# A change to a kernel

A Trainium2 kernel in Tile for eight cores. Each change is traced through the code before it is run; then its result is given, and at the end why.

## The inputs

From the reference program:

~~~python
D_MODEL = 1024
BATCH = 1
SEQ = 4096
DEPTH = 1
N_META = 16
RET_HEADS = 4
RET_WIDTH = D_MODEL // 2
RET_DV = RET_WIDTH // RET_HEADS
RET_DK = RET_DV // 2
RET_QK_WIDTH = RET_HEADS * RET_DK
CHUNK = 128
ROPE_BASE = 10000.0
POOL_WINDOWS = (2, 4, 8, 16)
POOL_GROUPS = len(POOL_WINDOWS)
POOL_WIDTH = D_MODEL // 2
POOL_CH = POOL_WIDTH // POOL_GROUPS
MIX_WIDTH = RET_WIDTH + POOL_WIDTH
IN_COLS = 2 * RET_QK_WIDTH + 2 * RET_WIDTH + POOL_WIDTH
N_GROUPS = 4
EXPERTS_PER_GROUP = 8
N_EXPERTS = N_GROUPS * EXPERTS_PER_GROUP
D_EXPERT = D_MODEL // 2
TOP_K = 2
MOE_BLOCK = 128
LN_EPS = 1e-5
GN_EPS = 1e-6
ALPHA = (2 * DEPTH) ** 0.25
BETA = (8 * DEPTH) ** -0.25
kernel_name = 'hybrid_retention_pool_hmoe'
_drawn_inputs = setup_float32
def setup_float32(seed: int = 0) -> dict:
    key = jax.random.key(0)
    ks = jax.random.split(key, 22)
    def nrm(k, shape, scale):
        return jax.random.normal(k, shape, jnp.float32) * scale
    return {
        'x': nrm(ks[0], (BATCH, SEQ, D_MODEL), 1.0),
        'meta_tokens': nrm(ks[1], (N_META, D_MODEL), 1.0),
        'ln_emb_g': 1.0 + nrm(ks[2], (D_MODEL,), 0.02),
        'ln_emb_b': nrm(ks[3], (D_MODEL,), 0.02),
        'w_in': nrm(ks[4], (DEPTH, D_MODEL, IN_COLS), D_MODEL ** -0.5),
        'pool_w': nrm(ks[5], (DEPTH, POOL_GROUPS, POOL_CH, POOL_CH), POOL_CH ** -0.5),
        'pool_b': nrm(ks[6], (DEPTH, POOL_GROUPS, POOL_CH), 0.01),
        'pool_scale': 1.0 + nrm(ks[7], (DEPTH, POOL_WIDTH), 0.02),
        'w_out': nrm(ks[8], (DEPTH, MIX_WIDTH, D_MODEL), BETA * MIX_WIDTH ** -0.5),
        'ln1_g': 1.0 + nrm(ks[9], (DEPTH, D_MODEL), 0.02),
        'ln1_b': nrm(ks[10], (DEPTH, D_MODEL), 0.02),
        'router_group_w': nrm(ks[11], (DEPTH, D_MODEL, N_GROUPS), D_MODEL ** -0.5),
        'router_group_b': nrm(ks[12], (DEPTH, N_GROUPS), 0.01),
        'router_expert_w': nrm(ks[13], (DEPTH, D_MODEL, N_EXPERTS), D_MODEL ** -0.5),
        'router_expert_b': nrm(ks[14], (DEPTH, N_EXPERTS), 0.01),
        'expert_w_gate': nrm(ks[15], (DEPTH, N_EXPERTS, D_MODEL, D_EXPERT), D_MODEL ** -0.5),
        'expert_w_up': nrm(ks[16], (DEPTH, N_EXPERTS, D_MODEL, D_EXPERT), D_MODEL ** -0.5),
        'expert_w_down': nrm(ks[17], (DEPTH, N_EXPERTS, D_EXPERT, D_MODEL), BETA * D_EXPERT ** -0.5),
        'ln2_g': 1.0 + nrm(ks[18], (DEPTH, D_MODEL), 0.02),
        'ln2_b': nrm(ks[19], (DEPTH, D_MODEL), 0.02),
    }
def setup_float32(seed=0):
    import zlib
    import numpy as np
    out = dict(_drawn_inputs(seed))
    spreads = {}
    factors = {'meta_tokens': 14.487,
     'pool_b': 7.91,
     'pool_scale': 5.467,
     'router_group_b': 19.037,
     'router_expert_b': 19.616,
     'ln2_g': 8.426,
     'ln2_b': 8.266,
     'ln_emb_b': 3.491}
    for name, (base, spread) in spreads.items():
        noise = np.random.default_rng([zlib.crc32(name.encode()), seed]).standard_normal(out[name].shape)
        drawn = base * np.exp(spread * noise) if base else spread * noise
        out[name] = __import__('jax').numpy.asarray(drawn.astype(out[name].dtype))
    for name, factor in factors.items():
        out[name] = (out[name] * factor).astype(out[name].dtype)
    return out
def setup_inputs():
    return {k: jnp.asarray(v).astype(jnp.bfloat16) for k, v in setup_float32(0).items()}
~~~

## The kernel

This version passes the check below. Parts that the changes do not touch are left out, as marked.

~~~python
import contextlib
import numpy as np
import ml_dtypes
import concourse.bass as bass
import concourse.tile as tile
from concourse import mybir
from concourse.libnrt import TRN2_NUM_CORES_PER_NODE as NODE, PhysicalAddress, get_dma_mask_from_physical, logical_to_physical_core_id
F32 = mybir.dt.float32
BF = mybir.dt.bfloat16
ALU = mybir.AluOpType
AF = mybir.ActivationFunctionType
AX = mybir.AxisListType
G8 = [list(range(8))]
P = 128
# ... lines 15 to 21 stand in the diff
NU = 11
NPOOL = 9
I32 = mybir.dt.int32
SAME = all(logical_to_physical_core_id(c, 0, trn_type="TRN2") == logical_to_physical_core_id(c, 1, trn_type="TRN2") for c in range(NODE))
ALPHA = 2.0 ** 0.25
# ... lines 27 to 29 left out
def _consts():
    c = {}
    h = np.arange(4)
    gam = 1.0 - 2.0 ** (-5.0 - h)
    inv = 10000.0 ** (-np.arange(32, dtype=np.float64) / 32)
    pos = np.arange(4112, dtype=np.float64)
    ang = (pos[:, None] * inv[None, :].astype(np.float32).astype(np.float64))
    cos, sin = np.cos(ang), np.sin(ang)
    cosf = np.concatenate([cos, cos], 1)
    sinf = np.concatenate([-sin, sin], 1)
# ... lines 40 to 42 left out
    dec = np.concatenate([dq, dk], 1)
    full = np.stack([cosf[:, None, :] * dec[:, :, None], sinf[:, None, :] * dec[:, :, None]], 1)
    full = full.reshape(4112, 2, 512)
    c["rope"] = full[16:].reshape(4096, 1024).astype(NPBF)
    ext = np.zeros((32, 2, 256))
    ext[:16] = full[:16, :, 256:]
    c["rope_ext"] = ext.reshape(32, 512).astype(NPBF)
    wst = np.zeros((8, 128, 9, 2))
# ... lines 51 to 57 left out
    g128 = np.zeros((8, 128, 2))
# ... lines 59 to 61 left out
    em = np.zeros((8, 128, 2))
# ... lines 63 to 65 left out
    def rows(a):
        return np.broadcast_to(np.asarray(a, np.float64)[None, None, :], (8, 128, len(a)))
    mine = np.arange(8.0)[:, None] + 8.0 * np.arange(4)[None, :]
    c["percore"] = np.concatenate([
        wst.reshape(8, 128, 18), g128, em,
# ... lines 71 to 76 stand in the diff
    for g, w in enumerate((2, 4, 8, 16)):
        for ii in range(128):
            for back in range(w):
                j = ii - back
# ... lines 81 to 87 left out
    m = np.zeros((128, 6, 128))
    jj, i2 = np.meshgrid(np.arange(128), np.arange(128), indexing="ij")
    m[:, 0] = (i2 >= jj)
    m[:, 1] = np.eye(128)
# ... lines 92 to 94 left out
    m[:, 5, 0:32] = np.arange(128)[:, None]
    m[:, 5, 32:64] = np.arange(32)[None, :]
# ... lines 97 to 100 left out
def load_early(k):
    nc, cp, sp = k.nc, k.cpool, k.nc.sync
    cs = _consts()
    k.dram = {n: nc.inline_tensor(v, name="c_" + n) for n, v in cs.items()}
    pid, x = k.pid, k.ins["x"]
    k.m128 = cp.tile([P, 6, 128], BF, name="m128")
# ... lines 107 to 124 stand in the diff
    sp.dma_start(out=k.xt[2][:], in_=x[0, bass.ds(pid * 512 + 256, 128), :])
    load_rope(0)
    sp.dma_start(out=k.xt[3][:], in_=x[0, bass.ds(pid * 512 + 384, 128), :])
    load_rope(1)
    sp.dma_start(out=k.w_in[:, :, 512:1024], in_=wi[:, :, 512:1024])
    load_rope(2)
    load_rope(3)
    k.xa = k.big.tile([32, D], BF, name="xa", offset=81 * 1024)
    k.xb = k.big.tile([32, D], BF, name="xb", offset=83 * 1024)
    for half in range(2):
        sp.dma_start(out=k.xa[16 * half:16 * half + 16], in_=x[0, bass.ds(k.hbase, 16), :])
        sp.dma_start(out=k.xb[16 * half:16 * half + 16], in_=k.ins["meta_tokens"][:, :])
    k.rope_ext = k.big.tile([32, 2, 256], BF, name="rope_ext", offset=91 * 1024)
    sp.dma_start(out=k.rope_ext[:], in_=k.dram["rope_ext"][:, :].rearrange("p (a b) -> p a b", a=2))
# ... lines 139 to 144 stand in the diff
    sp.dma_start(out=k.pool_w[:], in_=k.ins["pool_w"][0].rearrange("g c d -> c g d"))
    sp.dma_start(out=k.w_in[:, :, 1024:1536], in_=wi[:, :, 1024:1536])
    k.w_out = k.apool.tile([P, 8, D], BF, name="w_out")
    sp.dma_start(out=k.w_out[:], in_=k.ins["w_out"][0].rearrange("(k p) c -> p k c", p=128))
    k.bc = {}
    for n in ("ln1_g", "ln1_b"):
        k.bc[n] = cp.tile([P, D], BF, name="bc_" + n)
        sp.dma_start(out=k.bc[n][:], in_=k.ins[n][0].partition_broadcast(128))
    k.rw = k.apool.tile([P, 8, 36], BF, name="rw")
    sp.dma_start(out=k.rw[:, :, 32:36], in_=k.ins["router_group_w"][0].rearrange("(k p) c -> p k c", p=128))
    sp.dma_start(out=k.rw[:, :, 0:32], in_=k.ins["router_expert_w"][0].rearrange("(k p) c -> p k c", p=128))
    k.rb = k.apool.tile([P, 36], BF, name="rb")
    sp.dma_start(out=k.rb[:, 32:36], in_=k.ins["router_group_b"][0].partition_broadcast(128))
# ... lines 158 to 164 stand in the diff
    for g in range(4):
        nc.sync.dma_start(out=t_[:, g * kk:(g + 1) * kk], in_=k.ins[name][0, bass.ds(k.pid + 8 * g, 1)].rearrange("e (k p) c -> p (e k) c", p=128))
    return t_
def rstd(k, mv_mean, mv_var, n, w, eps, scale=1.0, name="rs"):
    nc = k.nc
    rs = k.small.tile([P, 2, w], F32, name=name)
    nc.gpsimd.tensor_scalar(rs[:n, 0], mv_var, scale * scale, eps * scale * scale, ALU.mult, ALU.add)
    nc.gpsimd.tensor_tensor(rs[:n, 0], rs[:n, 0], k.mhalf[:n, 0:w], ALU.pow)
    nc.vector.scalar_tensor_tensor(rs[:n, 1], mv_mean, -1.0, rs[:n, 0], ALU.mult, ALU.mult)
    return rs[:, 0], rs[:, 1]
def stats(k, parts, n=P):
    nc = k.nc
    st = k.small.tile([P, 2, 6], F32, name="st")
    for j in range(2):
        nc.vector.bn_stats(out=st[:n, j], in_=parts[j])
    mv = k.small.tile([P, 2], F32, name="mv")
    nc.vector.bn_aggr(out=mv[:n], in_=st[:n].rearrange("p a b -> p (a b)"))
    return mv
def embed_norm(k, src, n):
    nc = k.nc
    mv = stats(k, [src[:, 0:512], src[:, 512:1024]], n)
    rs, nmr = rstd(k, mv[:n, 0:1], mv[:n, 1:2], n, 1, 1e-5)
    xn = k.work.tile([P, D], BF, name="xn")
    nc.vector.tensor_scalar(xn[:n], src, rs[:n], nmr[:n], ALU.mult, ALU.add)
    return xn
def embed_T(k, xn, n, hT, off):
    nc = k.nc
    pt = k.ptr.tile([P, 8, 128], BF, name="tr")
    for j in range(8):
        nc.tensor.transpose(pt[:, j, :n], xn[:n, j * 128:(j + 1) * 128], k.ident[:n, :n])
    for j in range(8):
        if j % 2:
            nc.vector.tensor_scalar(hT[:, j, off:off + n], pt[:, j, :n], k.cols[:, j:j + 1], k.cols[:, 8 + j:9 + j], ALU.mult, ALU.add)
        else:
            nc.scalar.activation(hT[:, j, off:off + n], pt[:, j, :n], AF.Identity, bias=k.cols[:, 8 + j:9 + j], scale=k.cols[:, j:j + 1])
def proj(k, hT, off, n, a, b):
    nc = k.nc
    ps = k.pmm.tile([P, 512], F32, name="mm")
    for j in range(8):
        nc.tensor.matmul(ps[:n, :b - a], lhsT=hT[:, j, off:off + n], rhs=k.w_in[:, j, a:b], start=(j == 0), stop=(j == 7))
    return ps
def rope(k, ps, n, nh, tab, out, i):
# ... lines 207 to 209 left out
    nc.vector.tensor_tensor(a[:n, :w], ps[:n, :w], tab[:, 0, :], ALU.mult)
    pv = ps[:n, :w].rearrange("p (h s d) -> p h s d", s=2, d=32)
# ... lines 212 to 216 left out
def kv_state(k, kt, vt, n):
    nc = k.nc
    kv = k.pmm.tile([P, 512], F32, name="mm")
# ... lines 220 to 223 left out
def phase_a(k):
    nc, ap, cp, pc = k.nc, k.apool, k.cpool, k.percore
    def early(name, shape, kb, dt=BF):
        return k.big.tile(shape, dt, name=name, offset=int(kb * 1024))
# ... lines 228 to 230 left out
    locb = early("locb", [P, 2, 128], 80)
    loc = [early(f"loc{t}", [P, 2, 128], 85 + t, F32) for t in range(T - 2)]
    k.ra = [early(f"ra{i}", [P, 512], 87 + i) for i in range(2)]
    k.rb_ = [early(f"rb{i}", [P, 512], 89 + i) for i in range(2)]
# ... lines 235 to 241 stand in the diff
    sg = [ap.tile([P, 512], BF, name=f"sg{t}") for t in range(T)]
    kvg = [ap.tile([P, 2, 128], F32, name=f"kvg{t}") for t in range(T)]
    qz = [ap.tile([P, 2, 2, 128], BF, name=f"qz{t}") for t in range(T)]
# ... lines 245 to 251 stand in the diff
    nc.vector.memset(k.lg[:, :, 36:40], -1.0e30)
    g128 = [pc[:, 18 + pr:19 + pr] for pr in range(2)]
    def cols(a, b):
        pt = k.ptr.tile([P, 8, 128], BF, name="tr")
        nc.tensor.transpose(pt[:, 0, :b - a], (k.rows2 if a else k.rows)[:], k.ident[:b - a, :b - a])
        nc.vector.tensor_copy(k.cols[:, a:b], pt[:, 0, :b - a])
    def do_qk(t):
        rope(k, proj(k, hT, t * 128, P, 0, 512), P, 8, k.rope[t], qk[t][:], t)
    def do_v(t):
        nc.scalar.copy(v[t][:], proj(k, hT, t * 128, P, 512, 1024)[:])
    def do_kv(t):
        kv = kv_state(k, qk[t][:, 256:512], v[t], P)
        for pr in range(2):
            nc.scalar.mul(kvg[t][:, pr], kv[:, pr * 128:pr * 128 + 128], g128[pr])
        if t:
            prev = kvg[0] if t == 1 else loc[t - 2]
            for pr in range(2):
                out = locb[:, pr] if t == T - 1 else loc[t - 1][:, pr]
                nc.vector.scalar_tensor_tensor(out, prev[:, pr], g128[pr], kvg[t][:, pr], ALU.mult, ALU.add)
    cols(0, 16)
# ... lines 272 to 284 left out
    nc.vector.tensor_scalar(k.xb[:], k.xb[:], pc[:32, 21:22], None, ALU.mult)
    nc.vector.scalar_tensor_tensor(k.xa[:], k.xa[:], pc[:32, 20:21], k.xb[:], ALU.mult, ALU.add)
# ... lines 287 to 300 left out
    nc.scalar.copy(ve[:], proj(k, hTe, 0, 32, 512, 1024)[:32])
    def qkT(t):
        pt = k.ptr.tile([P, 8, 128], BF, name="tr")
        for j in range(4):
            nc.tensor.transpose(pt[:, j], qk[t][:, j * 128:j * 128 + 128], k.ident)
        nc.vector.tensor_copy(kT[t][:], pt[:, 2:4])
        nc.scalar.copy(qz[t][0:64, :, 0], pt[0:64, 0:2])
        nc.vector.tensor_copy(qz[t][64:128, :, 1], pt[64:128, 0:2])
    def scores(t):
        sc = k.pmm.tile([P, 512], F32, name="mm")
        for pr in range(2):
            nc.tensor.matmul(sc[:, pr * 256:pr * 256 + 256], lhsT=kT[t][:, pr], rhs=qz[t][:, pr].rearrange("p a b -> p (a b)"), start=True, stop=True)
        nc.vector.tensor_tensor(sT[t][:], sc[:].rearrange("p (h i) -> p h i", h=4), k.causal.unsqueeze(1).broadcast_to([P, 4, 128]), ALU.mult)
    def do_u(t):
        nc.scalar.copy(u[t][:], proj(k, hT, t * 128, P, 1536, 2048)[:])
    def do_gate(t):
        nc.scalar.activation(sg[t][:], proj(k, hT, t * 128, P, 1024, 1536)[:], AF.Silu)
    def pool1(t):
        pp = k.pmm.tile([P, 512], F32, name="mm")
# ... lines 320 to 326 left out
        nc.scalar.copy(pT[t % 2][:], pp[:])
    def pool2(t):
        p2 = k.pmm.tile([P, 512], F32, name="mm")
        for g in range(4):
# ... lines 331 to 339 stand in the diff
    qkT(1)
    do_u(0)
    scores(1)
    qkT(2)
# ... lines 344 to 353 stand in the diff
    pool1(0)
    do_u(3)
    pool1(1)
    pool2(0)
    do_gate(0)
    pool1(2)
    pool2(1)
# ... lines 361 to 368 stand in the diff
    nc.vector.tensor_copy(Rb[0][:], Rf[0][:])
    do_gate(2)
    pool2(3)
    def ret_out(t):
        ro = k.pmm.tile([P, 512], F32, name="mm")
# ... lines 374 to 377 left out
        if t < T - 1:
            a, b = Rf[t % 2], Rf[(t + 1) % 2]
            for pr in range(2):
                nc.vector.scalar_tensor_tensor(b[:, pr], a[:, pr], g128[pr], kvg[t][:, pr], ALU.mult, ALU.add)
            nc.vector.tensor_copy(Rb[t + 1][:], b[:])
        return ro
    def group_norm(t, ro):
        st = k.small.tile([P, 4, 6], F32, name="gst")
        mv = k.small.tile([P, 4, 2], F32, name="gmv")
        for h in range(4):
            nc.vector.bn_stats(out=st[:, h], in_=ro[:, h * 128:h * 128 + 128])
            nc.vector.bn_aggr(out=mv[:, h], in_=st[:, h])
        rs, nmr = rstd(k, mv[:, :, 0], mv[:, :, 1], P, 4, 1e-6, scale=ALPHA, name="grs")
        rn = k.work.tile([P, 512], BF, name="rn")
        for h in range(4):
            hs = slice(h * 128, h * 128 + 128)
            nc.scalar.activation(rn[:, hs], ro[:, hs], AF.Identity, bias=nmr[:, h:h + 1], scale=rs[:, h:h + 1])
        nc.vector.tensor_tensor(rn[:], rn[:], sg[t][:], ALU.mult)
        return rn
    def ret_T(t, rn):
        pt = k.ptr.tile([P, 8, 128], BF, name="tr")
        for h in range(4):
            nc.tensor.transpose(pt[:, h], rn[:, h * 128:h * 128 + 128], k.ident)
        nc.scalar.copy(mixT[:, 0:4, t * 128:t * 128 + 128], pt[:, 0:4])
    def out_proj(t):
        ts = slice(t * 128, t * 128 + 128)
        po = []
        for j in range(2):
            p_ = k.pmm.tile([P, 512], F32, name="mm")
            for i, kk in enumerate((4, 5, 6, 7, 0, 1, 2, 3)):
                nc.tensor.matmul(p_[:], lhsT=mixT[:, kk, ts], rhs=k.w_out[:, kk, j * 512:j * 512 + 512], start=(i == 0), stop=False)
            for kk in range(4):
                nc.tensor.matmul(p_[:, kk * 128:kk * 128 + 128], lhsT=hT[:, 4 * j + kk, ts], rhs=k.ident, start=False, stop=(kk == 3))
# ... lines 411 to 432 stand in the diff
    k.wd = load_expert(k, "expert_w_down", 0, 4)
    for n in ("ln2_g", "ln2_b"):
        k.bc[n] = k.cpool.tile([P, D], BF, name="bc_" + n)
        nc.sync.dma_start(out=k.bc[n][:], in_=k.ins[n][0].partition_broadcast(128))
    rn0 = group_norm(0, ro)
    ro1 = ret_out(1)
    ret_T(0, rn0)
    po0 = out_proj(0)
    rn1 = group_norm(1, ro1)
# ... lines 442 to 467 stand in the diff
    for j in range(2):
        js = slice(j * 512, j * 512 + 512)
# ... lines 470 to 478 stand in the diff
    nc.vector.tensor_copy(gif[:], gi[:, 0:1])
    off = k.small.tile([P, 4], F32, name="goff")
    nc.vector.tensor_scalar(off[:], k.i36[:, 0:4], gif[:], -1.0e30, ALU.not_equal, ALU.mult)
    msk = k.small.tile([P, 32], F32, name="emsk")
    nc.vector.tensor_tensor(msk[:].rearrange("p (g e) -> p g e", g=4), lg[:, t, 0:32].rearrange("p (g e) -> p g e", g=4), off[:].unsqueeze(2).broadcast_to([P, 4, 8]), ALU.add)
    nc.vector.max_with_indices(k.em[:, t], k.ei[:, t], msk[:])
    nc.vector.tensor_copy(k.pay[:, t], k.ei[:, t, 0:2])
def weights(k):
    nc, mp = k.nc, k.mpool
    d = mp.tile([P, T, 4], F32, name="gd")
    nc.vector.tensor_tensor(d[:], k.lg[:, :, 32:36], k.gm[:, :, 0:1].broadcast_to([P, T, 4]), ALU.subtract)
    th = mp.tile([P, T, 4], F32, name="gth")
    nc.scalar.activation(th[:], d[:], AF.Tanh, scale=0.5)
# ... lines 492 to 494 left out
    nc.scalar.activation(t2[:], dd[:], AF.Tanh, scale=0.5)
# ... lines 496 to 500 left out
    nc.vector.tensor_reduce(gs[:], th[:], AX.X, ALU.add)
# ... lines 502 to 506 left out
    nc.vector.tensor_tensor(k.w12[:], k.w12[:], gp[:].unsqueeze(2).broadcast_to([P, T, 2]), ALU.mult)
def route(k):
    nc, mp = k.nc, k.mpool
    pt = k.ptr.tile([P, 8, 128], BF, name="tr")
    nc.tensor.transpose(pt[:8, 0], k.pay[:].rearrange("p a b -> p (a b)"), k.ident)
    payT = mp.tile([8, 128], BF, name="payT")
    nc.vector.tensor_copy(payT[:], pt[:8, 0])
    every = k.every_r
# ... lines 515 to 518 left out
    cc.wait_inc(cc.sems[2], k.h1_inc, acquire=[k.h1all[:, :]])
    weights(k)
    sinc = mp.tile([P, 129], F32, name="sinc")
    nc.vector.memset(sinc[:, 0:1], 0.0)
# ... lines 523 to 529 stand in the diff
    mine = k.mine.unsqueeze(2).broadcast_to([P, 4, 32])
    nc.vector.tensor_tensor(MA[:, 0:4], E[:, 0:1].broadcast_to([P, 4, 32]), mine, ALU.is_equal)
    nc.vector.tensor_tensor(M2[:], E[:, 1:2].broadcast_to([P, 4, 32]), mine, ALU.is_equal)
    nc.vector.tensor_tensor(MA[:, 0:4], MA[:, 0:4], M2[:], ALU.add)
    MAf = MA[:].rearrange("p a b -> p (a b)")
    ps = k.pmm.tile([P, 512], F32, name="mm")
    nc.tensor.matmul(ps[:, 256:384], lhsT=k.ones, rhs=MAf[:, 0:128], start=True, stop=True)
    nc.tensor.matmul(ps[:, 0:128], lhsT=k.tri, rhs=MAf[:, 0:128], start=True, stop=True)
# ... lines 538 to 540 left out
    nc.vector.tensor_tensor_scan(sinc[:, 1:129], k.onesf, ps[:, 256:384], 0.0, ALU.mult, ALU.add)
# ... lines 542 to 545 left out
    nc.vector.tensor_tensor(sl[:], sinc[:, 0:128].rearrange("p (a b) -> p a b", a=4), ps[:, 0:128].rearrange("p (a b) -> p a b", a=4), ALU.add)
# ... lines 547 to 553 left out
    nc.vector.tensor_tensor(sl[:], sl[:], adj[:].unsqueeze(2).broadcast_to([P, 4, 32]), ALU.add)
# ... lines 555 to 558 left out
    slot = mp.tile([P, 32], F32, name="slot")
# ... lines 560 to 569 left out
def owner_side(k):
    nc, mp = k.nc, k.mpool
    i8 = k.i36[:, 0:8]
    oi = mp.tile([P, T, 2], I32, name="oi")
    nc.vector.tensor_copy(oi[:], k.ei[:, :, 0:2])
    nc.vector.tensor_scalar(oi[:], oi[:], 7, None, ALU.bitwise_and)
    eif = mp.tile([P, T, 2], F32, name="eif")
    nc.vector.tensor_copy(eif[:], oi[:])
    O = mp.tile([P, 2, T, 8], BF, name="O")
    for j in range(2):
# ... lines 580 to 585 stand in the diff
    tm = mp.tile([P, T, 8], F32, name="rtm")
    rd = mp.tile([P, 2, T], F32, name="rrd")
    for j in range(2):
        nc.vector.tensor_tensor(tm[:], O[:, j], ps[:, 0:32].rearrange("p (a b) -> p a b", a=T), ALU.mult)
        nc.vector.tensor_reduce(recv[:, j], tm[:], AX.X, ALU.add)
    ej = eif[:].rearrange("p t j -> p j t")
    nc.vector.tensor_scalar(rd[:], recv[:], float(CAP), None, ALU.is_ge)
    nc.vector.scalar_tensor_tensor(recv[:], ej, float(CAP), recv[:], ALU.mult, ALU.add)
    ov = mp.tile([P, 2, T], F32, name="rov")
    nc.vector.tensor_scalar(ov[:], ej, float(OVER - CAP), 7.0 * CAP, ALU.mult, ALU.add)
    nc.vector.tensor_tensor(rd[:], rd[:], ov[:], ALU.mult)
    k.recv_i = mp.tile([P, 2, T], I32, name="recv_i")
    nc.vector.tensor_tensor(k.recv_i[:], recv[:], rd[:], ALU.add)
    k.dg = mp.tile([P, T, 2, 128], BF, name="dg")
    for t in range(T):
        for j in range(2):
            nc.gpsimd.tensor_scalar(k.dg[:, t, j], k.ident, k.w12[:, t, j:j + 1], 1.0 / ALPHA, ALU.mult, ALU.mult)
def block_groups(k):
    nc, mp, nb = k.nc, k.mpool, k.nb
# ... lines 605 to 611 left out
def finish_route(k):
    nc, mp, MA = k.nc, k.mpool, k.MA
    pr = k.pmm.tile([P, 512], F32, name="mm")
    nc.tensor.matmul(pr[:, 0:32], lhsT=k.tri, rhs=MA[:, 4], start=True, stop=True)
    rr = mp.tile([P, 32], F32, name="rr")
    r1 = mp.tile([P, 32], F32, name="rr1")
    nc.vector.tensor_scalar(r1[:], pr[:, 0:32], float(CAP), None, ALU.is_ge)
    nc.vector.tensor_tensor(rr[:], pr[:, 0:32], k.own_base, ALU.add)
    nc.vector.tensor_tensor(r1[:], r1[:], k.own_over, ALU.mult)
    nc.vector.tensor_tensor(rr[:], rr[:], r1[:], ALU.add)
    rri = mp.tile([P, 32], I32, name="rri")
    nc.vector.tensor_scalar(rri[:], rr[:], 1.0, None, ALU.add)
    rhl = mp.tile([P, 2, 32], I32, name="rhl")
    nc.vector.tensor_scalar(rhl[:, 0], rri[:], 5, None, ALU.arith_shift_right)
    nc.vector.tensor_scalar(rhl[:, 1], rri[:], 31, None, ALU.bitwise_and)
    k.V = mp.tile([P, 2, 32], BF, name="V")
    nc.vector.tensor_copy(k.V[:], rhl[:])
# ... lines 629 to 656 stand in the diff
    def step(i):
        nc.tensor.matmul(psv, lhsT=lo[:, i], rhs=rhs[:, :, i], start=(i == 0), stop=(i == 31))
    return step, psv
def lists(k, b0):
# ... lines 661 to 667 stand in the diff
    for i in range(32):
        step(i)
    L = mp.tile([P, 2, NB], F32, name="L")
    nc.vector.tensor_copy(L[:], psv)
    tok = mp.tile([P, NB], I32, name=f"tok{b0}")
    nc.vector.scalar_tensor_tensor(tok[:], L[:, 1], 128.0, L[:, 0], ALU.mult, ALU.add)
    return tok, oh
def ret_lists(k, oh, b0):
    nc, mp = k.nc, k.mpool
    step, psv = list_of(k, oh, k.lo, (k.V[:, 0], k.V[:, 1]), "ret")
    for i in range(32):
        step(i)
    L = mp.tile([P, 2, NB], F32, name="L2")
    nc.vector.tensor_copy(L[:], psv)
    nc.vector.tensor_scalar(L[:, 1], L[:, 1], -1.0, None, ALU.add)
    ret = mp.tile([P, NB], I32, name=f"ret{b0}")
    nc.vector.scalar_tensor_tensor(ret[:], L[:, 0], 32.0, L[:, 1], ALU.mult, ALU.add)
    return ret
def gather(k, tok, b, name="xg", bufs=3):
    nc = k.nc
    xg = k.mwork.tile([P, D], BF, name=name, bufs=bufs)
    nc.gpsimd.indirect_dma_start(out=xg[:], out_offset=None, in_=k.h1all[:, :], in_offset=bass.IndirectOffsetOnAxis(ap=tok[:, b:b + 1], axis=0))
    return xg
def run_blocks(k, b0, bs, tok, ret, xg, ahead, hooks=()):
    nc, wk = k.nc, k.mwork
    def xT_of(xg):
        pt = k.ptr.tile([P, 8, 128], BF, name="tr")
        for j in range(8):
            nc.tensor.transpose(pt[:, j], xg[:, j * 128:j * 128 + 128], k.ident)
        xT = wk.tile([P, 8, 128], BF, name="xT")
        nc.vector.tensor_copy(xT[:], pt[:])
        return xT
    def half(xT, w, eg):
        ps = k.pmm.tile([P, 512], F32, name="mm")
        for j in range(8):
            nc.tensor.matmul(ps[:], lhsT=xT[:, j], rhs=w[:, bass.ds(eg * 8 + j, 1)], start=(j == 0), stop=(j == 7))
        return ps
    def aT_of(a):
        pt = k.ptr.tile([P, 8, 128], BF, name="tr")
        for j in range(4):
            nc.tensor.transpose(pt[:, j], a[:, j * 128:j * 128 + 128], k.ident)
        aT = wk.tile([P, 4, 128], BF, name="aT")
        nc.vector.tensor_copy(aT[:], pt[:, 0:4])
        return aT
    def down(aT, b, eg):
        y = wk.tile([P, D], BF, name="y", bufs=3)
        for h in range(2):
            py = k.pmm.tile([P, 512], F32, name="mm")
            for j in range(4):
                nc.tensor.matmul(py[:], lhsT=aT[:, j], rhs=k.wd[:, bass.ds(eg * 4 + j, 1), h * 512:h * 512 + 512], start=(j == 0), stop=(j == 3))
            (nc.scalar.copy if h else nc.vector.tensor_copy)(y[:, h * 512:h * 512 + 512], py[:])
        nc.gpsimd.indirect_dma_start(out=k.sendb[:, :], out_offset=bass.IndirectOffsetOnAxis(ap=ret[0][:, b:b + 1], axis=0), in_=y[:], in_offset=None, oob_is_err=False)
    todo = [b for b in (*bs, *ahead) if b not in xg]
    xT = xT_of(xg[bs[0]])
    k.xT0 = xT
    prev = None
    for i, b in enumerate([*bs, None]):
        if b is not None:
            eg = nc.values_load(k.egi[0:1, b0 + b:b0 + b + 1], engines=(mybir.EngineType.PE,), min_val=0, max_val=3, skip_runtime_bounds_check_because="computed below 4")
            if todo:
                nxt = todo.pop(0)
                xg[nxt] = gather(k, tok, nxt, "xg_ahead", 1) if nxt in ahead else gather(k, tok, nxt)
            pg = half(xT, k.wg, eg)
            sl = wk.tile([P, 512], BF, name="silu")
# ... lines 732 to 745 stand in the diff
            prev = (act, b, eg)
    return prev[0]
def more_blocks(k, b0):
    tok, oh = lists(k, b0)
    ret = [ret_lists(k, oh, b0)]
    run_blocks(k, b0, list(range(NB)), tok, ret, {0: gather(k, tok, 0), 1: gather(k, tok, 1)}, [])
def moe(k):
    nc, tc = k.nc, k.tc
    k.lo = k.mpool.tile([P, 32, 128], BF, name="oh_lo")
    with tc.manual_schedule(engines={mybir.EngineType.DVE}):
        route(k)
# ... lines 757 to 781 stand in the diff
    with tc.If(regs > NU):
        last = run_blocks(k, 0, list(range(NU, NB)), tok, ret, xg, [])
        nc.vector.tensor_scalar(k.done[:], last[:, 0:2], 0.0, 1e-5 / (ALPHA * ALPHA), ALU.mult, ALU.add)
        with tc.If(regs > NB):
            more_blocks(k, NB)
        with tc.If(regs > 2 * NB):
            more_blocks(k, 2 * NB)
def finish(k, out):
# ... lines 790 to 793 left out
    land = k.big.tile([P, 8, T, D], BF, name="land", offset=32 * 1024)
    ov = out.rearrange("(r t p) d -> t p r d", t=T, p=P)
    engines = [mybir.EngineType.Pool, mybir.EngineType.SP]
    with tc.collective(replica_groups=G8, shared_outs=[land[:]] + [r[:, :] for r in k.recvb], sems=2 * T + 1) as cc:
# ... lines 798 to 817 left out
            cc.wait_inc(cc.sems[2 * T], sum(i for _, i in sent), acquire=[d for d, _ in sent])
        with tc.manual_schedule(engines={mybir.EngineType.Pool}):
            ys = {}
# ... lines 821 to 828 stand in the diff
            for t in range(T):
                o = k.mwork.tile([P, D], BF, name="o")
                combine(k, t, ys[t], o)
                send(t, o)
def gather_results(k, t):
    nc = k.nc
    ys = []
    for j in range(2):
        yg = k.big.tile([P, D], BF, name=f"yg{t}{j}", offset=(4 * t + 2 * j) * 1024)
        nc.gpsimd.indirect_dma_start(out=yg[:], out_offset=None, in_=k.recvb[t][:, :], in_offset=bass.IndirectOffsetOnAxis(ap=k.recv_i[:, j, t:t + 1], axis=0))
        ys.append(yg)
    return ys
def combine(k, t, ys, o):
    nc, wk = k.nc, k.mwork
    po = []
    for h in range(2):
        hs = slice(h * 512, h * 512 + 512)
        p_ = k.pmm.tile([P, 512], F32, name="mm")
        nc.tensor.matmul(p_[:], lhsT=k.ident, rhs=k.h1[t][:, hs], start=True, stop=False)
        for j in range(2):
            nc.tensor.matmul(p_[:], lhsT=k.dg[:, t, j], rhs=ys[j][:, hs], start=False, stop=(j == 1))
        po.append(p_)
    mv = stats(k, [p[:] for p in po])
    rs = k.small.tile([P, 3], F32, name="rs2")
    nc.scalar.activation(rs[:, 0:1], mv[:, 1:2], AF.Sqrt, bias=k.eps2)
    nc.vector.reciprocal(rs[:, 1:2], rs[:, 0:1])
    nc.vector.scalar_tensor_tensor(rs[:, 2:3], mv[:, 0:1], -1.0, rs[:, 1:2], ALU.mult, ALU.mult)
    normalize(k, po, o, "ln2_g", "ln2_b", rs[:, 1:2], rs[:, 2:3])
def kernel(tc, ins, outs):
    nc = tc.nc
    k = Ctx()
    k.nc, k.tc, k.ins = nc, tc, ins
    k.pid = nc.partition_id()
    k.hbase = nc.s_assert_within((k.pid * 512 + 4080) % 4096, 0, 4080)
    k.h1all = nc.dram_tensor("h1all", [4096, D], BF)
    k.sendb = nc.dram_tensor("sendb", [T * 1024, D], BF)
    k.recvb = [nc.dram_tensor(f"recvb{t}", [1024, D], BF) for t in range(T)]
    def ag_h1(t):
        dst = k.h1all[:, :].rearrange("(r t p) d -> t p r d", t=T, p=P)[t]
        k.h1_inc += k.cc.remote_dma_broadcast_einops(dst, k.h1[t][:], remote_sem=k.cc.sems[2], repeat="R p d -> S p R d", exact_deps=True)
    k.h1_inc = 0
    k.ag_h1 = ag_h1
    with (
        tc.sbuf_pool(name="const", bufs=1) as k.cpool,
        tc.sbuf_pool(name="big", bufs=1) as k.big,
        tc.sbuf_pool(name="small", bufs=4) as k.small,
        tc.psum_pool(name="pmm", bufs=6) as k.pmm,
        tc.psum_pool(name="ptr", bufs=2) as k.ptr,
        contextlib.ExitStack() as st2,
    ):
        k.every_st = k.cpool.tile([P, 8, 2, 128], BF, name="every_st")
        k.every_r = k.cpool.tile([8, 8, 128], BF, name="every_r")
        k.gm = k.cpool.tile([P, T, 8], F32, name="gm")
        k.em = k.cpool.tile([P, T, 8], F32, name="em")
        k.ei = k.cpool.tile([P, T, 8], mybir.dt.uint32, name="ei")
        k.pay = k.cpool.tile([P, T, 2], BF, name="pay")
        with contextlib.ExitStack() as st:
            k.cc = st.enter_context(tc.collective(replica_groups=G8, shared_outs=[k.every_st[:], k.every_r[:], k.h1all[:, :]], sems=3))
            with tc.sbuf_pool(name="work", bufs=2) as k.work, tc.sbuf_pool(name="apool", bufs=1) as k.apool:
# ... lines 888 to 891 left out
            k.work = k.mwork
            moe(k)
        finish(k, outs[0][0])
~~~

## The check

Each version is built for the chip and then run in the instruction-level simulator with its race detector on. The run must end, and the outputs must be finite and agree with the reference within bounds. A version can fail by a data race, a semaphore race, a deadlock, NaN or inf, wrong values, a read of memory that it has not written, or a refusal by the build. The simulator fills memory that was never written with NaN and refuses most reads of bytes that still belong to an earlier tile. Tile gives a tile its slot at its first write; tiles of one tag take their slots in the order in which the code first writes them, while other ready work may be reordered; a deadlock over slots is found when the kernel is built.

## Change 1, to the kernel above

~~~diff
--- before.py
+++ after.py
@@ -15,7 +15,7 @@
 D = 1024
 T = 4
 NE = 32
-PCW = 23 + 4 + 36 + 128 + 32 + 32 + 36 + 4
+PCW = 23 + 4 + 36 + 128 + 32 + 32 + 36 + 1 + 4
 CAP = 60
 OVER = 128 - CAP
 NB = 12
@@ -71,6 +71,7 @@
         np.broadcast_to(np.arange(8.0)[:, None, None], (8, 128, 1)),
         np.broadcast_to(mine[:, None, :], (8, 128, 4)),
         rows(np.arange(36.0)), rows(np.ones(128)), rows((np.arange(8.0)[:, None] * CAP + 1024.0 * np.arange(4)).reshape(-1)), rows(np.repeat(np.arange(8.0), 4) * (OVER - CAP) + 7.0 * CAP), rows(128.0 * np.arange(36)),
+        np.broadcast_to(np.arange(128.0)[None, :, None], (8, 128, 1)),
         np.full((8, 128, 4), -0.5),
     ], 2).reshape(8 * 128, PCW).astype(np.float32)
     band = np.zeros((128, 4, 3, 128))
@@ -107,18 +108,19 @@
     sp.dma_start(out=k.m128[:], in_=k.dram["m128"][:, :].rearrange("p (a b) -> p a b", a=6))
     k.causal, k.ident, k.tri, k.i128b, k.ones = (k.m128[:, i] for i in range(5))
     k.ptile = k.m128[:, 5, 0:64]
+    k.w_in = k.big.tile([P, 8, 2048], BF, name="w_in", offset=0)
+    wi = k.ins["w_in"][0].rearrange("(k p) c -> p k c", p=128)
+    sp.dma_start(out=k.w_in[:, 0:2, 0:512], in_=wi[:, 0:2, 0:512])
     k.xt = [k.big.tile([P, D], BF, name=f"x{t}", offset=(64 + 2 * t) * 1024) for t in range(T)]
     for t in range(2):
         sp.dma_start(out=k.xt[t][:], in_=x[0, bass.ds(pid * 512 + t * 128, 128), :])
     k.rows = k.apool.tile([16, 128], BF, name="rows")
-    k.rows2 = k.apool.tile([8, 128], BF, name="rows2")
+    k.rows2 = k.apool.tile([24, 128], BF, name="rows2")
     sp.dma_start(out=k.rows[0:8], in_=k.ins["ln_emb_g"][:].rearrange("(k p) -> k p", p=128))
     sp.dma_start(out=k.rows[8:16], in_=k.ins["ln_emb_b"][:].rearrange("(k p) -> k p", p=128))
     k.percore = cp.tile([P, PCW], F32, name="percore")
     sp.dma_start(out=k.percore[:], in_=k.dram["percore"][bass.ds(pid * 128, 128), :])
-    k.w_in = k.big.tile([P, 8, 2048], BF, name="w_in", offset=0)
-    wi = k.ins["w_in"][0].rearrange("(k p) c -> p k c", p=128)
-    sp.dma_start(out=k.w_in[:, :, 0:512], in_=wi[:, :, 0:512])
+    sp.dma_start(out=k.w_in[:, 2:8, 0:512], in_=wi[:, 2:8, 0:512])
     k.rope = [k.big.tile([P, 2, 512], BF, name=f"rope{t}", offset=(72 + 2 * t) * 1024) for t in range(T)]
     def load_rope(t):
         sp.dma_start(out=k.rope[t][:], in_=k.dram["rope"][bass.ds(pid * 512 + t * 128, 128), :].rearrange("p (a b) -> p a b", a=2))
@@ -139,6 +141,8 @@
     sp.dma_start(out=k.w_in[:, :, 1536:2048], in_=wi[:, :, 1536:2048])
     sp.dma_start(out=k.rows2[0:4], in_=k.ins["pool_b"][0])
     sp.dma_start(out=k.rows2[4:8], in_=k.ins["pool_scale"][0].rearrange("(k p) -> k p", p=128))
+    sp.dma_start(out=k.rows2[8:16], in_=k.ins["ln1_g"][0].rearrange("(k p) -> k p", p=128))
+    sp.dma_start(out=k.rows2[16:24], in_=k.ins["ln1_b"][0].rearrange("(k p) -> k p", p=128))
     k.band = k.apool.tile([P, 4, 3, 128], BF, name="band")
     sp.dma_start(out=k.band[:], in_=k.dram["band"][:, :].rearrange("p (a b c) -> p a b c", a=4, b=3))
     k.pool_w = k.apool.tile([P, 4, 128], BF, name="pool_w")
@@ -158,7 +162,7 @@
     sp.dma_start(out=k.rb[:, 0:32], in_=k.ins["router_expert_b"][0].partition_broadcast(128))
     pc = k.percore
     k.me, k.mine, k.i36, k.onesf = pc[:, 22:23], pc[:, 23:27], pc[:, 27:63], pc[:, 63:191]
-    k.own_base, k.own_over, k.i36x128, k.mhalf = pc[:, 191:223], pc[:, 223:255], pc[:, 255:291], pc[:, 291:295]
+    k.own_base, k.own_over, k.i36x128, k.pidx, k.mhalf = pc[:, 191:223], pc[:, 223:255], pc[:, 255:291], pc[:, 291:292], pc[:, 292:296]
 def load_expert(k, name, kb, kk):
     nc = k.nc
     t_ = k.big.tile([P, 4 * kk, 4096 // kk], BF, name=name, offset=kb * 1024)
@@ -235,7 +239,6 @@
     u = [ap.tile([P, 512], BF, name=f"u{t}") for t in range(T)]
     ue = ap.tile([32, 512], BF, name="ue")
     pT = [ap.tile([P, 512], BF, name=f"pT{i}") for i in range(2)]
-    kvm = ap.tile([P, 2, 128], F32, name="kvms")
     hT = ap.tile([P, 8, 512], BF, name="hT")
     mixT = ap.tile([P, 8, 512], BF, name="mixT")
     v = [ap.tile([P, 512], BF, name=f"v{t}") for t in range(T)]
@@ -245,7 +248,7 @@
     sT = [ap.tile([P, 4, 128], BF, name=f"sT{t}") for t in range(T)]
     Rf = [ap.tile([P, 2, 128], F32, name=f"R{i}") for i in range(2)]
     Rb = [ap.tile([P, 2, 128], BF, name=f"Rb{t}") for t in range(T)]
-    k.cols = ap.tile([P, 32], F32, name="cols")
+    k.cols = ap.tile([P, 64], F32, name="cols")
     k.lg = cp.tile([P, T, 40], F32, name="lg")
     for t in range(T):
         nc.vector.memset(qz[t][:], 0.0)
@@ -331,9 +334,10 @@
             cs = slice(g * 128, g * 128 + 128)
             nc.tensor.matmul(p2[:, cs], lhsT=k.pool_w[:, g], rhs=pT[t % 2][:, cs], start=True, stop=True)
         for g in range(4):
-            nc.scalar.activation(mixT[:, 4 + g, t * 128:t * 128 + 128], p2[:, g * 128:g * 128 + 128], AF.Identity, bias=k.cols[:, 28 + g:29 + g], scale=k.cols[:, 24 + g:25 + g])
+            nc.scalar.activation(mixT[:, 4 + g, t * 128:t * 128 + 128], p2[:, g * 128:g * 128 + 128], AF.Identity, bias=k.cols[:, 44 + g:45 + g], scale=k.cols[:, 40 + g:41 + g])
     kvp = kv_state(k, ke, ve, 16)
-    nc.vector.tensor_copy(kvm[:], kvp[:, 0:256].rearrange("p (a b) -> p a b", a=2))
+    for pr in range(2):
+        nc.vector.tensor_scalar(Rf[0][:, pr], kvp[:, pr * 128:pr * 128 + 128], pc[:, 16 + pr:17 + pr], None, ALU.mult)
     qkT(0)
     nc.scalar.copy(ue[:], proj(k, hTe, 0, 32, 1536, 2048)[:32])
     scores(0)
@@ -344,10 +348,11 @@
     do_u(1)
     scores(2)
     qkT(3)
-    cols(16, 24)
-    nc.vector.tensor_tensor(k.cols[:, 28:32], k.cols[:, 16:20], k.cols[:, 20:24], ALU.mult)
-    nc.vector.tensor_scalar(k.cols[:, 28:32], k.cols[:, 28:32], 1.0 / ALPHA, None, ALU.mult)
-    nc.vector.tensor_scalar(k.cols[:, 24:28], k.cols[:, 20:24], 1.0 / ALPHA, None, ALU.mult)
+    cols(16, 40)
+    nc.vector.tensor_tensor(k.cols[:, 44:48], k.cols[:, 16:20], k.cols[:, 20:24], ALU.mult)
+    nc.vector.tensor_scalar(k.cols[:, 44:48], k.cols[:, 44:48], 1.0 / ALPHA, None, ALU.mult)
+    nc.vector.tensor_scalar(k.cols[:, 40:44], k.cols[:, 20:24], 1.0 / ALPHA, None, ALU.mult)
+    prepare_router(k)
     do_u(2)
     scores(3)
     k.wu = load_expert(k, "expert_w_up", 32, 8)
@@ -361,8 +366,6 @@
     do_gate(1)
     pool1(3)
     pool2(2)
-    for pr in range(2):
-        nc.vector.tensor_scalar(Rf[0][:, pr], kvm[:, pr], pc[:, 16 + pr:17 + pr], None, ALU.mult)
     for c in range(8):
         for pr in range(2):
             nc.vector.scalar_tensor_tensor(Rf[0][:, pr], every[:, c, pr], pc[:, 2 * c + pr:2 * c + pr + 1], Rf[0][:, pr], ALU.mult, ALU.add)
@@ -411,22 +414,28 @@
             po.append(p_)
         return po
     def ln1(t, po):
+        zb = k.work.tile([P, D], BF, name="zb")
+        nc.scalar.copy(zb[:, 0:512], po[0][:])
+        nc.vector.tensor_copy(zb[:, 512:1024], po[1][:])
+        k.pend = (t, zb, po)
+    def logits():
+        t, zb, po = k.pend
+        zT = k.work.tile([P, 8, 128], BF, name="zT")
+        pt = k.ptr.tile([P, 8, 128], BF, name="tr")
+        for j in range(8):
+            nc.tensor.transpose(pt[:, j], zb[:, j * 128:j * 128 + 128], k.ident)
+        nc.vector.tensor_copy(zT[:, 0:4], pt[:, 0:4])
+        nc.scalar.copy(zT[:, 4:8], pt[:, 4:8])
+        rs, nmr = ln_coef(k, po, ALPHA)
+        ps = k.pmm.tile([P, 512], F32, name="mm")
+        for j in range(8):
+            nc.tensor.matmul(ps[:, :36], lhsT=zT[:, j], rhs=k.grw[:, j], start=(j == 0), stop=(j == 7))
+        route_tile(k, t, ps, rs, nmr)
         h1 = cp.tile([P, D], BF, name=f"h1_{t}")
         k.h1.append(h1)
-        layer_norm(k, po, h1, "ln1_g", "ln1_b", ALPHA)
+        normalize(k, po, h1, "ln1_g", "ln1_b", rs, nmr)
         if t < T - 1:
             k.ag_h1(t)
-    def logits(t):
-        pt = k.ptr.tile([P, 8, 128], BF, name="tr")
-        h1T = k.work.tile([P, 8, 128], BF, name="h1T")
-        for j in range(8):
-            nc.tensor.transpose(pt[:, j], k.h1[t][:, j * 128:j * 128 + 128], k.ident)
-        nc.vector.tensor_copy(h1T[:, 0:4], pt[:, 0:4])
-        nc.scalar.copy(h1T[:, 4:8], pt[:, 4:8])
-        ps = k.pmm.tile([P, 512], F32, name="mm")
-        for j in range(8):
-            nc.tensor.matmul(ps[:, :36], lhsT=h1T[:, j], rhs=k.rw[:, j], start=(j == 0), stop=(j == 7))
-        route_tile(k, t, ps)
     k.h1 = []
     ro = ret_out(0)
     do_gate(3)
@@ -442,26 +451,39 @@
     ln1(0, po0)
     ro2 = ret_out(2)
     ret_T(1, rn1)
+    logits()
     po1 = out_proj(1)
     rn2 = group_norm(2, ro2)
-    logits(0)
     ln1(1, po1)
     ro3 = ret_out(3)
     ret_T(2, rn2)
+    logits()
     po2 = out_proj(2)
     rn3 = group_norm(3, ro3)
-    logits(1)
     ln1(2, po2)
     ret_T(3, rn3)
+    logits()
     po3 = out_proj(3)
-    logits(2)
     ln1(3, po3)
-    logits(3)
-def layer_norm(k, parts, out, g, b, scale=1.0):
-    nc = k.nc
+    logits()
+def ln_coef(k, parts, scale=1.0):
     mv = stats(k, [p[:] for p in parts])
-    rs, nmr = rstd(k, mv[:, 0:1], mv[:, 1:2], P, 1, 1e-5 / (scale * scale))
-    normalize(k, parts, out, g, b, rs, nmr)
+    return rstd(k, mv[:, 0:1], mv[:, 1:2], P, 1, 1e-5 / (scale * scale))
+def prepare_router(k):
+    nc, ap = k.nc, k.apool
+    k.grw = ap.tile([P, 8, 36], BF, name="grw")
+    bB = k.work.tile([P, 8, 128], BF, name="zT")
+    for j in range(8):
+        nc.vector.tensor_scalar(k.grw[:, j], k.rw[:, j], k.cols[:, 24 + j:25 + j], None, ALU.mult)
+        nc.vector.tensor_scalar(bB[:, j], k.ones, k.cols[:, 32 + j:33 + j], None, ALU.mult)
+    ps = k.pmm.tile([P, 512], F32, name="mm")
+    for j in range(8):
+        nc.tensor.matmul(ps[:, 0:36], lhsT=k.ones, rhs=k.grw[:, j], start=(j == 0), stop=(j == 7))
+    for j in range(8):
+        nc.tensor.matmul(ps[:, 64:100], lhsT=bB[:, j], rhs=k.rw[:, j], start=(j == 0), stop=(j == 7))
+    k.rc = ap.tile([P, 2, 36], F32, name="rc")
+    nc.vector.tensor_copy(k.rc[:, 0], ps[:, 0:36])
+    nc.vector.tensor_tensor(k.rc[:, 1], ps[:, 64:100], k.rb[:], ALU.add)
 def normalize(k, parts, out, g, b, rs, nmr):
     nc = k.nc
     xn = k.work.tile([P, D], BF, name="xn")
@@ -470,9 +492,11 @@
         nc.scalar.activation(xn[:, js], parts[j][:], AF.Identity, bias=nmr, scale=rs)
         nc.vector.tensor_tensor(xn[:, js], xn[:, js], k.bc[g][:, js], ALU.mult)
         nc.vector.tensor_tensor(out[:, js], xn[:, js], k.bc[b][:, js], ALU.add)
-def route_tile(k, t, ps):
+def route_tile(k, t, ps, rs, nmr):
     nc, lg = k.nc, k.lg
-    nc.vector.tensor_tensor(lg[:, t, 0:36], ps[:, :36], k.rb[:], ALU.add)
+    cst = k.small.tile([P, 36], F32, name="lgc")
+    nc.vector.scalar_tensor_tensor(cst[:], k.rc[:, 0], nmr, k.rc[:, 1], ALU.mult, ALU.add)
+    nc.vector.scalar_tensor_tensor(lg[:, t, 0:36], ps[:, :36], rs, cst[:], ALU.mult, ALU.add)
     gi = k.small.tile([P, 8], mybir.dt.uint32, name="gi")
     nc.vector.max_with_indices(k.gm[:, t], gi[:], lg[:, t, 32:40])
     gif = k.small.tile([P, 1], F32, name="gif")
@@ -523,7 +547,7 @@
     pt = k.ptr.tile([P, 8, 128], BF, name="tr")
     for c in range(8):
         nc.tensor.transpose(pt[:, c, 0:8], every[:, c], k.ident[:8, :8])
-    E = mp.tile([P, 2, 32], BF, name="E")
+    k.E = E = mp.tile([P, 2, 32], BF, name="E")
     nc.vector.tensor_copy(E[:].rearrange("p v (c t) -> p c t v", c=8), pt[:, :, 0:8].rearrange("p c (t v) -> p c t v", v=2))
     MA = mp.tile([P, 5, 32], BF, name="MA")
     M2 = mp.tile([P, 4, 32], BF, name="M2")
@@ -580,6 +604,7 @@
         nc.vector.tensor_tensor(O[:, j], eif[:, :, j:j + 1].broadcast_to([P, T, 8]), i8.unsqueeze(1).broadcast_to([P, T, 8]), ALU.is_equal)
     Os = mp.tile([P, T, 8], BF, name="Os")
     nc.vector.tensor_tensor(Os[:], O[:, 0], O[:, 1], ALU.add)
+    yield
     ps = k.pmm.tile([P, 512], F32, name="mm")
     nc.tensor.matmul(ps[:, 0:32], lhsT=k.tri, rhs=Os[:].rearrange("p a b -> p (a b)"), start=True, stop=True)
     recv = mp.tile([P, 2, T], F32, name="recv")
@@ -629,28 +654,29 @@
 def max_count(k):
     nc, mp = k.nc, k.mpool
     i8 = k.i36[:, 0:8]
-    pt = k.ptr.tile([P, 8, 128], BF, name="tr")
-    for c in range(8):
-        nc.tensor.transpose(pt[:, c, 0:8], k.every_r[:, c], k.ident[:8, :8])
     ei = mp.tile([P, 64], I32, name="mc_i")
-    nc.vector.tensor_copy(ei[:].rearrange("p (c w) -> p c w", c=8), pt[:, :, 0:8])
+    nc.vector.tensor_copy(ei[:], k.E[:].rearrange("p v w -> p (v w)"))
     nc.vector.tensor_scalar(ei[:], ei[:], 7, None, ALU.bitwise_and)
     ef = mp.tile([P, 64], BF, name="mc_f")
     nc.vector.tensor_copy(ef[:], ei[:])
     oa = mp.tile([P, 8, 64], BF, name="oa")
     nc.vector.tensor_tensor(oa[:], ef[:].unsqueeze(1).broadcast_to([P, 8, 64]), i8.unsqueeze(2).broadcast_to([P, 8, 64]), ALU.is_equal)
+    ob = mp.tile([P, 8, 32], BF, name="ob")
+    nc.vector.tensor_tensor(ob[:], oa[:, :, 0:32], oa[:, :, 32:64], ALU.add)
+    yield
     pc_ = k.pmm.tile([P, 512], F32, name="mm")
-    nc.tensor.matmul(pc_[:], lhsT=k.ones, rhs=oa[:].rearrange("p a b -> p (a b)"), start=True, stop=True)
-    cnt = mp.tile([P, 256], F32, name="cnt")
-    nc.vector.tensor_reduce(cnt[:], pc_[:].rearrange("p (a b) -> p a b", b=2), AX.X, ALU.add)
+    nc.tensor.matmul(pc_[:, 0:256], lhsT=k.ones, rhs=ob[:].rearrange("p a b -> p (a b)"), start=True, stop=True)
     mx = mp.tile([P, 1], F32, name="mxc")
-    nc.vector.tensor_reduce(mx[:], cnt[:], AX.X, ALU.max)
+    nc.vector.tensor_reduce(mx[:], pc_[:, 0:256], AX.X, ALU.max)
     k.mci = mp.tile([P, 1], I32, name="mci")
     nc.vector.tensor_copy(k.mci[:], mx[:])
 def list_of(k, oh, lo, vals, name):
     nc, mp = k.nc, k.mpool
     rhs = mp.tile([P, 2, 32, NB], BF, name="rhs_" + name)
     for v in range(2):
+        if vals[v] is None:
+            nc.scalar.mul(rhs[:, v], oh[:], k.pidx)
+            continue
         nc.vector.tensor_tensor(rhs[:, v], oh[:], vals[v].unsqueeze(2).broadcast_to([P, 32, NB]), ALU.mult)
     ps = k.pmm.tile([P, 512], F32, name="mm")
     psv = ps[:, 0:2 * NB].rearrange("p (v b) -> p v b", v=2)
@@ -661,7 +687,7 @@
     nc, mp = k.nc, k.mpool
     oh = mp.tile([P, 32, NB], BF, name="oh_hi")
     nc.vector.tensor_tensor(oh[:], k.shi[:].unsqueeze(2).broadcast_to([P, 32, NB]), k.i36x128[:, b0:b0 + NB].unsqueeze(1).broadcast_to([P, 32, NB]), ALU.is_equal)
-    step, psv = list_of(k, oh, k.lo, (k.ptile[:, 0:32], k.ptile[:, 32:64]), "tok")
+    step, psv = list_of(k, oh, k.lo, (None, k.ptile[:, 32:64]), "tok")
     if b0 == 0:
         for i in range(32):
             (nc.gpsimd if i >= 32 - NPOOL else nc.vector).tensor_scalar(k.lo[:, i], k.i128b, k.slo[:, i:i + 1], None, ALU.is_equal)
@@ -732,14 +758,14 @@
             nc.scalar.activation(sl[:], pg[:], AF.Silu)
         if prev:
             aT = aT_of(prev[0])
+        if i < len(hooks):
+            hooks[i]()
         if b is not None:
             pu = half(xT, k.wu, eg)
             act = wk.tile([P, 512], BF, name="act")
             nc.vector.tensor_tensor(act[:], sl[:], pu[:], ALU.mult)
             if i + 1 < len(bs):
                 xT = xT_of(xg[bs[i + 1]])
-        if i < len(hooks):
-            hooks[i]()
         if prev:
             down(aT, prev[1], prev[2])
         if b is not None:
@@ -757,25 +783,28 @@
         tok, oh = lists(k, 0)
         xg = {b: gather(k, tok, b) for b in range(3)}
         block_groups(k)
+        finish_route(k)
+        ret = [ret_lists(k, oh, 0)]
     z = k.mpool.tile([P, D], BF, name="zero")
-    ret = []
+    counts, owner = max_count(k), owner_side(k)
     def clear(a, b):
         for t in range(T):
             for q in range(a, b, P):
                 n = min(P, b - q)
                 nc.sync.dma_start(out=k.sendb[t * 1024 + q:t * 1024 + q + n, :], in_=z[:n])
     def hook0():
+        next(counts)
         nc.scalar.mul(z[:], k.xT0[:].rearrange("p a b -> p (a b)"), 0.0)
         clear(0, 8 * CAP)
-        finish_route(k)
-        ret.append(ret_lists(k, oh, 0))
-        max_count(k)
+        next(owner)
+    def hook1():
+        next(counts, None)
         k.mxr = nc.values_load(k.mci[0:1, 0:1], engines=(mybir.EngineType.SP, mybir.EngineType.Pool), min_val=0, max_val=128, skip_runtime_bounds_check_because="computed below 129")
         with tc.If(k.mxr > CAP):
             clear(8 * CAP, 1024)
-    def hook1():
-        owner_side(k)
-    last = run_blocks(k, 0, list(range(NU)), tok, ret, xg, list(range(NU, NB)), (hook0, hook1))
+    def hook2():
+        next(owner, None)
+    last = run_blocks(k, 0, list(range(NU)), tok, ret, xg, list(range(NU, NB)), (hook0, hook1, hook2))
     k.done = k.mpool.tile([P, 2], F32, name="done")
     nc.vector.tensor_scalar(k.done[:], last[:, 0:2], 0.0, 1e-5 / (ALPHA * ALPHA), ALU.mult, ALU.add)
     regs = nc.values_load(k.egi[0:1, 36:37], min_val=0, max_val=36, skip_runtime_bounds_check_because="computed below 37")
@@ -821,8 +850,8 @@
             results(0)
             results(1)
             ys[0] = gather_results(k, 0)
+            ys[1] = gather_results(k, 1)
             results(2)
-            ys[1] = gather_results(k, 1)
             results(3)
             ys[2] = gather_results(k, 2)
             ys[3] = gather_results(k, 3)
~~~

### Trace

1. Hunks in order.
- PCW grows by 1; a partition-index column joins `percore`.
- The `w_in` load is split (k 0:2, then 2:8); `rows2` becomes 24 rows.
- Two DMAs fill `rows2[8:24]` with ln1_g and ln1_b.
- `k.pidx` is added; `k.mhalf` moves to 292:296.
- `kvms` goes; `cols` widens to 64; the `pool2` columns move to 40:48.
- `kvp` is scaled straight into `Rf[0]`; `cols(16, 40)`; `prepare_router` is called.
- `ln1` saves `zb`; `logits` takes the rest; tags `zb`, `zT`, `lgc`, `grw`, `rc` are new and `h1T` goes.
- `k.E` is kept; `owner_side` and `max_count` become generators; the counts use E and `ob`.
- `list_of` gains an ACT path.
- `hooks` run before `pu`; `finish_route` and `ret_lists` move into the DVE manual schedule; three hooks.
- `ys[1]` is gathered before `results(2)`.

2. Constant columns. 23+4+36+128+32+32+36 = 291, so `pidx` is 291:292 and `mhalf` 292:296; PCW = 296. The new array has shape (8,128,1) and is placed just before the -0.5 block, as the slices assume. `rstd` reads up to `mhalf[:n, 0:4]`. This agrees.

3. Loads. `w_in[:, 0:2, 0:512]` and `[:, 2:8, 0:512]` cover all eight k rows, and each read j = 0..7 of `proj` comes after the load that covers its row, by Tile's tracked dependencies. `rows2` gets 0:4, 4:8, 8:16 and 16:24, so all 24 rows are written before `k.rows2[:]` is transposed with `ident[:24,:24]` into `pt[:,0,:24]`. Then cols 16:20 = pool_b, 20:24 = pool_scale, 24:32 = g, 32:40 = b. The derived scale goes to 40:44 and bias to 44:48, which `pool2` reads as `40+g` and `44+g`. `pool2(0)` comes later in the code. Sound.

4. Does anything write `Rf[0]` between the early scaling and the loop over c? `Rf` is written only there and in `ret_out`, which comes after the loop. The PSUM input `kvp` and pointer scalar `pc[:,16+pr]` are legal on VectorE. The product is the one formerly taken from the fp32 copy.

5. `prepare_router`. `rw` and `rb` are loaded in `load_early`; those SP DMAs wait on no printed compute. `grw[:,j] = rw[:,j]*g`, and `bB[:,j]` holds b in every column. First group: ps[:,0:36] accumulates j = 0..7. Second group: ps[:,64:100], same bank, with its own `start=True` at j = 0. Does that start damage the first sum? The Trainium skill's PSUM page says the first matmul's flag clears bits over the bank, not data, and the first group has finished adding. Both regions keep their sums. `rc[:,0]` = Σ g·w, `rc[:,1]` = Σ b·w + rb. One PSUM operand each.

6. The algebra of `logits`. h1 = (z·rs + nmr)·g + b, with nmr = -mean·rs. So h1·W = rs·(z·gW) + nmr·Σ gW + b·W. `cst = rc0*nmr + rc1`; `lg = ps*rs + cst`. This matches. The mean term uses the same rounded `grw` as the product. `zb` is one bf16 rounding where h1 had several; rounding `grw` adds an error of similar size to the one already present. A few near ties could route differently, but nothing systematic. `lg[:,t,36:40]` keeps -1e30.

7. Slots in phase A. Tag `mm` has six. First writes run ro, gate(3), ro1, po0a, po0b, ro2, ps0, po1a, po1b, ro3, ps1. At ps0 the held ones are po0a, po0b, ro2 and perhaps ro1, whose release needs only `group_norm(1)`, earlier in the code. At po1 the po0 pair is released by `normalize`, which needs ps0's statistics and `zb`, not po1. The middle trip (po1, ro3, ps1) has the same shape; the last is po3a, po3b, ps3. No reader needs a later slot. `zT`: bB, zT0, zT1 in two slots, bB freed by matmuls that precede zT0. `k.pend` is set by each `ln1` and read by the next `logits`: 0, 1, 2, 3.

8. Space in phase A, bytes per partition. apool as printed: rows 512, band 3072, pool_w 1024, w_out 16384, rw 576, rb 96, u 4096, ue 1024, pT 2048, hT 8192, mixT 8192, v 4096, sg 4096, kvg 4096, qz 4096, sT 4096, Rf 2048, Rb 2048, cols 256, grw 576, rc 288 = 70912. big to 96 KiB (from `land`) is 98304. const is about 26.4 thousand. work: xn 4096, rn 2048, zb 4096, zT 4096 = 14336. small is about 2.8 thousand. The sum is near 212.7 thousand against about 208 KiB = 212992, by the SBUF page's approximate usable size. Net growth is about 4.7 thousand, after `kvms` gave back 1024. The printed part fits barely; lines 228-230 and 888-891 are left out, and any further apool tile there would decide it. This stays open as the main risk, without a printed line that exceeds the limit.

9. `list_of` with None. `nc.scalar.mul(rhs[:, v], oh[:], k.pidx)` scales by a [P,1] fp32 operand, the form used for `kvg`. `ptile[:,0:32]` held the partition number; the product is an integer up to 127, exact in bf16. The matmuls read `rhs` after it by tracked dependency.

10. Early `finish_route`. It reads `k.MA[:,4]`, which lines 538-558 or so must set in `route`, and `own_base`; `ret_lists` reads `oh`, `k.lo` and `k.V`, all written above. Could the fixed DVE order close a cycle? `pr` needs MA; its DVE readers follow; V follows; the `ret` matmuls need V and lo; L2 follows. Every arrow goes forward.

11. `max_count`. E is (v, c·t). For w = 0, `ob` adds oa at 0 and 32; w = 17: 17 and 49; w = 31: 31 and 63. These are the v pairs formerly reduced with b=2. The values are at most 2, the matmul sums over 128 tokens in fp32, and 8×32 = 256 columns are reduced. The same maximum results.

12. Hooks and `sendb`. At i = 0: `next(counts)` stops before PSUM, z is written from xT0, `clear(0, 480)`, `next(owner)` stops after Os. At i = 1: `aT_of`, then hook1 finishes counts, sets `mci`, loads `mxr`, and clears 480:1024 under `If`. Only then does `down(aT, prev[1], prev[2])` issue the first scatter. Could a scatter precede a clear? At i = 0 `prev` is None, so no. The scatter/clear overlap on `sendb` is in code order for Tile's dependencies. At i = 2: `next(owner, None)` sets `recv_i` and `dg`, long before `finish`. A middle trip, i = 5, has no hook; i = 11 is the closing None. `ret[0]` exists before `run_blocks`.

13. `ys[1]` reads `recvb[1]` after `results(1)`, which is printed above it; its tiles at 4 to 8 KiB do not meet `land` at 32 KiB. Closed by that order.

14. Weighing. No fault follows from the printed lines. The riskiest new access is the conditional clear of `sendb` moved to hook1, closed by its place ahead of `down(aT, prev[1], prev[2])` at i = 1. What remains is the tight SBUF total (build refusal) and slight routing differences. The forecast is that the version will pass.

Verdict before the run: it passes the check (chance of passing: 81 in 100).

### Result

The version passed the check.

## Why change 1 passed

A near version deadlocked:

~~~text
concourse.bass_interp.DeadlockException: Deadlock detected!
Tile kvms_214 (needed by I-556, InstTensorCopy from kernel.py::340) is waiting for a slot of tag 'offset=94208 bytes=1024 bufs=1 align_bytes=32' of pool 'big' (bufs=1); live tiles on the bytes of that tag's free slots: expert_w_gate_536.
If tiles on the same bytes must be live at the same time, give one of them other bytes, for example with offset= or a larger ring window.
Core 0, ins I-791, InstTensorScalarPtr from kernel.py::370 deadlocked waiting for instruction I-556, InstTensorCopy from kernel.py::340 to complete in instruction I-791
[cut]
~~~

From that version to this one:

~~~diff
--- before.py
+++ after.py
@@ -240,5 +240,4 @@
     ue = ap.tile([32, 512], BF, name="ue")
     pT = [ap.tile([P, 512], BF, name=f"pT{i}") for i in range(2)]
-    kvm = k.big.tile([P, 2, 128], F32, name="kvms", offset=92 * 1024)
     hT = ap.tile([P, 8, 512], BF, name="hT")
     mixT = ap.tile([P, 8, 512], BF, name="mixT")
@@ -338,5 +337,6 @@
             nc.scalar.activation(mixT[:, 4 + g, t * 128:t * 128 + 128], p2[:, g * 128:g * 128 + 128], AF.Identity, bias=k.cols[:, 44 + g:45 + g], scale=k.cols[:, 40 + g:41 + g])
     kvp = kv_state(k, ke, ve, 16)
-    nc.vector.tensor_copy(kvm[:], kvp[:, 0:256].rearrange("p (a b) -> p a b", a=2))
+    for pr in range(2):
+        nc.vector.tensor_scalar(Rf[0][:, pr], kvp[:, pr * 128:pr * 128 + 128], pc[:, 16 + pr:17 + pr], None, ALU.mult)
     qkT(0)
     nc.scalar.copy(ue[:], proj(k, hTe, 0, 32, 1536, 2048)[:32])
@@ -367,6 +367,4 @@
     pool1(3)
     pool2(2)
-    for pr in range(2):
-        nc.vector.tensor_scalar(Rf[0][:, pr], kvm[:, pr], pc[:, 16 + pr:17 + pr], None, ALU.mult)
     for c in range(8):
         for pr in range(2):
~~~

The easiest place to break was the early state from `kvp`, which must outlive its PSUM tile until the loop over `c`. The near version kept it in `kvm = k.big.tile([P, 2, 128], F32, name="kvms", offset=92 * 1024)`. The message says that `kvms_214`, needed by the `InstTensorCopy` I-556, waited for the slot at offset 94208 (92 KiB), 1024 bytes, whose bytes a live `expert_w_gate_536` held. I-791, an `InstTensorScalarPtr`, in turn waited for I-556; its line, 370, is in the near version the removed `Rf[0]` scaling that read `kvm`. The rule comes from the message: tiles on the same bytes of pool `big` cannot be live together. The weight tile took the bytes first because Tile keeps the first writes of overlapping tiles in program order, and its first write comes earlier; its load is on a left-out line.

In this version no `kvms` exists. `nc.vector.tensor_scalar(Rf[0][:, pr], kvp[:, pr * 128:pr * 128 + 128], ...)` puts the product at once into `Rf[0]`, an `ap.tile` with its own bytes in `apool`. No printed line writes `Rf[0]` between there and the loop over `c`. In the kernel before the change, `kvms` was protected by lying in `apool`, where no expert weights are placed.

On a chip. No chip run of this version is shown, and a pass in the simulator leaves that open.

The trace in hindsight. The forecast was right. Step 4 decided it: no writer of `Rf[0]` between the scaling and the loop. It did not consider the overlap in `big`, which this version avoids.

Step 7 is false where it says that `normalize` needs the statistics of ps0 and `zb`: it reads the `po` pair, and its `rs` and `nmr` come from `stats` of that same pair, so it reads neither. Its conclusion, that the release does not need po1, stands.

The printed apool terms of step 8 do add up to 70912, with `rows` and `rows2` together as 512. Its "sum" rested on approximate const and small sizes and on left-out lines; the pass settles that the space suffices.

Step 10 leaned on left-out lines for MA[:,4], and step 6 guessed that routing changes are not systematic; the pass settles both for these inputs.

To carry over. When a change moves or removes a tile placed by `offset=` in a shared pool, check which other tiles own those bytes between its first write and its last read. A value kept in a tile with bytes of its own avoids that wait.
